# A change to a kernel

A Trainium2 kernel in raw Bass for eight cores. Each change is traced through the code before it is run; then its result is given, and at the end why.

## The inputs

From the reference program:

~~~python
D_MODEL = 1024
BATCH = 16
SEQ = 2048
DEPTH = 2
EPS = 1e-6
POOL_WINDOWS = (2, 4, 8, 16)
POOL_GROUPS = 4
POOL_DH = D_MODEL // 8
POOL_WIDTH = POOL_GROUPS * POOL_DH
CONV_WIDTH = D_MODEL // 2
CONV_K = 3
AB_IN = POOL_WIDTH + 3 * CONV_WIDTH
AB_OUT = POOL_WIDTH + CONV_WIDTH
SGU_CHUNK = 128
SGU_GROUPS = 4
SGU_DH = D_MODEL // 8
SGU_WIDTH = SGU_GROUPS * SGU_DH
SB_HEADS = 8
SB_DH = 64
SB_WIDTH = SB_HEADS * SB_DH
SB_BLOCK = 128
CD_IN = 2 * SGU_WIDTH + 3 * SB_WIDTH
CD_OUT = SGU_WIDTH + SB_WIDTH
D_FF = 4 * D_MODEL
N_AB = (DEPTH + 1) // 2
N_CD = DEPTH // 2
kernel_name = 'hybrid_pool_conv_sgu_stickbreak_trunk'
def setup_inputs(seed: int = 0) -> dict:
    key = jax.random.key(seed)
    ks = jax.random.split(key, 20)
    nrm = jax.random.normal
    f32 = jnp.float32
    res_scale = 1.0 / math.sqrt(2 * DEPTH)
    return {
        'x': nrm(ks[0], (BATCH, SEQ, D_MODEL), f32),
        'mix_norm_g': 1.0 + 0.01 * nrm(ks[1], (DEPTH, D_MODEL), f32),
        'mlp_norm_g': 1.0 + 0.01 * nrm(ks[2], (DEPTH, D_MODEL), f32),
        'ab_w_in': nrm(ks[3], (N_AB, D_MODEL, AB_IN), f32) * D_MODEL ** -0.5,
        'pool_w': nrm(ks[4], (N_AB, POOL_GROUPS, POOL_DH, POOL_DH), f32) * POOL_DH ** -0.5,
        'pool_scale': 1.0 + 0.02 * nrm(ks[5], (N_AB, POOL_GROUPS, POOL_DH), f32),
        'conv_w': nrm(ks[6], (N_AB, CONV_K, CONV_WIDTH), f32) * CONV_K ** -0.5,
        'conv_b': 0.01 * nrm(ks[7], (N_AB, CONV_WIDTH), f32),
        'ab_w_out': nrm(ks[8], (N_AB, AB_OUT, D_MODEL), f32) * AB_OUT ** -0.5 * res_scale,
        'cd_w_in': nrm(ks[9], (N_CD, D_MODEL, CD_IN), f32) * D_MODEL ** -0.5,
        'sgu_norm_g': 1.0 + 0.01 * nrm(ks[10], (N_CD, SGU_WIDTH), f32),
        'sgu_norm_b': 0.01 * nrm(ks[11], (N_CD, SGU_WIDTH), f32),
        'sgu_w': nrm(ks[12], (N_CD, SGU_GROUPS, SGU_CHUNK, SGU_CHUNK), f32) * SGU_CHUNK ** -0.5,
        'sgu_b': 1.0 + 0.01 * nrm(ks[13], (N_CD, SGU_GROUPS, SGU_CHUNK), f32),
        'cd_w_out': nrm(ks[14], (N_CD, CD_OUT, D_MODEL), f32) * CD_OUT ** -0.5 * res_scale,
        'mlp_w1': nrm(ks[15], (DEPTH, D_MODEL, D_FF), f32) * D_MODEL ** -0.5,
        'mlp_w2': nrm(ks[16], (DEPTH, D_FF, D_MODEL), f32) * D_FF ** -0.5 * res_scale,
        'final_norm_g': 1.0 + 0.01 * nrm(ks[17], (D_MODEL,), f32),
    }
~~~

## The kernel

This version passes the check below. Parts that the changes do not touch are left out, as marked.

~~~python
import contextlib
import numpy as np
import concourse.bass as bass
import concourse.mybir as mybir
from concourse.bass_utils import run_bass_kernel_spmd
F32 = mybir.dt.float32
BF16 = mybir.dt.bfloat16
AF = mybir.ActivationFunctionType
ALU = mybir.AluOpType
NCORES = 8
SEQ = 2048
D = 1024
NSEQ = 2
EPS = 1e-6
RING = 16
HT = 1024
NT = 2
NST = 10
NW = 2
NWT = 8
NB1 = 108
NB2 = 72
NBLK = NB1 + NB2
NCF = 128
ZB = (0, 1, 2)
NRMB = (3, 4)
DB = (5, 6, 7)
MIXW = 0.35
AVLAG = 10
def _blk(W, col0):
    return np.ascontiguousarray(
        W[:, col0:col0 + 128].reshape(8, 128, 128).transpose(1, 0, 2)).reshape(128, 1024)
def _mov(W, col0):
    m = np.ascontiguousarray(
        W[:, col0:col0 + 512].reshape(8, 128, 512).transpose(1, 0, 2)).reshape(128, 4, 1024)
    return [np.ascontiguousarray(m[:, i]) for i in range(4)]
def _mlp_blocks(inp, l):
    w1 = inp["mlp_w1"][l]
    w2 = inp["mlp_w2"][l]
    out = []
    for p in range(2):
        for j in range(16):
            out.append(_blk(w1, (p * 16 + j) * 128))
        for c in range(8):
            for q in range(2):
                r0 = p * 2048 + q * 1024
                out.append(_blk(w2[r0:r0 + 1024], c * 128))
    return out
def _prep_weights(inp):
# ... lines 50 to 73 left out
    def col8(v):
        return v.reshape(8, 128).T
# ... lines 76 to 90 left out
    cg = np.concatenate([
        np.tile(inp["sgu_norm_g"][0].reshape(1, 512), (128, 1)),
        np.tile(inp["sgu_norm_b"][0].reshape(1, 512), (128, 1)),
        np.tile(inp["sgu_b"][0].reshape(1, 512), (128, 1)),
# ... lines 95 to 101 left out
    tril = np.tile((j <= k).astype(np.float32), (1, 4))
    sg = np.concatenate([wT, tril], axis=1).astype(np.float32)
    return dict(wblk=wblk, cf=cf, cb=cb, sg=sg, cg=cg)
class Port:
    def __init__(self, eng, sem):
        self.eng = eng
        self.sem = sem
        self.seen = {}
    def wait_ge(self, name, v):
        if v > self.seen.get(name, 0):
            self.eng.wait_ge(self.sem[name], v)
            self.seen[name] = v
class Plan:
    def __init__(self):
# ... lines 116 to 119 left out
        self.pend = []
        self.blk_next = self.blk_use = self.blk_done = 0
        self.bank_rr = 0
        self.bank_out = [None] * 3
        self.nst = self.nfree = self.nsq = self.nrm = self.nvb = 0
        self.st_end = [[] for _ in range(NST)]
        self.vb_end = [0] * 4
        self.sq_end = [0] * 4
        self.rm_end = [[], []]
        self.slot_end = [0] * RING
        self.slot_use = [0] * RING
        self.h_in = [[None] * NT for _ in range(8)]
        self.h_out = [[[] for _ in range(NT)] for _ in range(8)]
        self.xn_v = [[("xn", 0)] * 8 for _ in range(NT)]
        self.xn_mm = [0] * NT
        self.xn_st = [None] * NT
        self.xn_out = [[None] * 8 for _ in range(NT)]
        self.hid_out = [[None] * 8 for _ in range(NT)]
        self.cg_end = []
        self.mix_v = [[None] * 16 for _ in range(NT)]
        self.mix_mm = [0] * NT
        self.mix_cs = [0] * NT
        self.mixer_pl = 0
        self.q_v = [[0] * NT for _ in range(4)]
        self.k_v = [[0] * 4 for _ in range(4)]
        self.V_v = [0] * 16
        self.hsp_v = {}
        self.md = {}
        self.unit = 0
        self.qslot = 3
        self.q_end = [0] * 4
        self.w_end = [0] * NWT
        self.w_own = [None] * NWT
    def up(self, name, by=1):
        self.n[name] = self.n.get(name, 0) + by
        return self.n[name]
    def now(self, name):
        return self.n.get(name, 0)
    def put(self, k, **f):
        f["k"] = k
        self.steps.append(f)
        return f
    def later(self, d, fn, key=None):
        self.pend.append((self.tick + d, self.seq, key, fn))
        self.seq += 1
    def _go(self, item):
        self.pend.remove(item)
        item[3]()
    def step(self):
        self.tick += 1
        while True:
            due = [p for p in self.pend if p[0] <= self.tick]
            if not due:
                break
            self._go(min(due, key=lambda p: p[:2]))
    def need(self, key):
        while any(p[2] == key for p in self.pend):
            self._go(min(self.pend, key=lambda p: p[:2]))
    def prefetch(self, upto=None, after=None):
        while self.blk_next < min(self.blk_done + RING, len(self.blk_seq)) and (upto is None or self.blk_next < upto):
            gb = self.blk_next
            if gb == 2:
                self.put("ldcb", after=after)
            slot = gb % RING
            self.slot_use[slot] = self.up(("ring", slot), 16)
            self.put("ldw", slot=slot, b=self.blk_seq[gb], after=after, mm=self.slot_end[slot])
            self.blk_next += 1
    def take(self, n):
        if self.blk_use + n > self.blk_next:
            self.need("ldw")
        gb = self.blk_use
        self.blk_use += n
        assert self.blk_use <= self.blk_next, (self.blk_use, self.blk_next, self.blk_done)
        return [((gb + i) % RING, self.slot_use[(gb + i) % RING]) for i in range(n)]
    def release(self, n=1):
        def go():
            self.blk_done += n
            self.prefetch()
        self.later(2, go, "ldw")
    def open_bank(self):
        b = self.bank_rr
        self.bank_rr = (b + 1) % 3
        return dict(bank=DB[b], free=self.bank_out[b], slot_b=b)
    def dense(self, k, by, of, t, slots, bank=None, half=None, **f):
        b = bank or self.open_bank()
        mm = self.now("mm") + 1 if half == 0 else self.up("mm")
        for sl, _ in slots:
            self.slot_end[sl] = mm
        need = None
        if of == "xn":
            need = list(self.xn_v[t])
            self.xn_mm[t] = mm
        elif of == "mix":
            need = self.mix_v[t][8:16] if half == 1 else self.mix_v[t][0:8]
            self.mix_mm[t] = mm
        g = self.put(k, bank=b["bank"], free=b["free"], of=of, t=t, slots=slots, need=need, mm=mm, half=half, **f)
        if half != 0:
            g["ev"] = self.up(by)
            self.bank_out[b["slot_b"]] = (by, g["ev"])
        return g
    def stile(self):
        i = self.nst
        self.nst = (i + 1) % NST
        return i
    def rtile(self):
        i = self.nfree
        self.nfree = (i + 1) % 3
        return 7 + i
    def setup(self):
        self.put("ones")
        self.up("cst", 1 + NW)
        for c in range(8):
            self.load_x(0, 0, c, 0, ("sp", "act")[c % 2])
            if c == 1:
                self.put("ldcf")
        for gb in range(RING):
            self.prefetch(gb + 1, after=5 if gb < 2 else 7)
        for c in range(8):
            self.load_x(0, 0, c, 1, "sp", wring=5)
        self.put("ldsg")
    def load_cg(self):
        self.up("cg", 16)
        self.put("ldcg", diff=2 * self.unit)
    def setup_late(self):
        self.load_cg()
        self.put("wmt")
        self.wmt_v = self.up("pl")
    def load_x(self, s, f, c, t, eng="sp", wring=None):
        self.h_in[c][t] = (("h", c, t), self.up(("h", c, t), 16))
        self.put("ldx", s=s, f=f, c=c, t=t, eng=eng, wring=wring, out=self.h_out[c][t])
        self.h_out[c][t] = []
    def load_h(self, s, f, c, t):
        self.h_in[c][t] = (("h", c, t), self.up(("h", c, t), 16))
        self.put("ldh", s=s, f=f, c=c, t=t, out=self.h_out[c][t], hs=self.hsp_v[s, f, c, t])
        self.h_out[c][t] = []
    def spill_h(self, s, f, c, t):
        v = self.up(("hs", c, t), 16)
        self.hsp_v[s, f, c, t] = v
        dev = self.h_in[c][t]
        self.later(3, lambda: self.put("sph", s=s, f=f, c=c, t=t, dev=dev), ("ld", c, t))
        self.h_out[c][t] = self.h_out[c][t] + [(("hs", c, t), v)]
    def load_next(self, nxt, c, t):
        if nxt is None:
            return
        kind, s, f = nxt
        if kind == 1:
            self.load_x(s, f, c, t, "act")
        else:
            self.load_h(s, f, c, t)
    def load_mix(self, s, f, t):
        self.later(4, lambda: self._load_mix(s, f, t), ("mx", t))
    def _load_mix(self, s, f, t):
        v = self.up(("mx", t), 16)
        self.put("ldm", s=s, f=f, t=t, mm=self.mix_mm[t], cs=self.mix_cs[t], md=[self.md[s, f, c, t] for c in (0, 4, 5, 6, 7)])
        self.mix_v[t][0:8] = [(("mx", t), v)] * 8
    def store_xn(self, t):
        v = self.up(("xs", t), 16)
        xn = self.xn_v[t][7]
        self.later(3, lambda: self.put("stx", t=t, xn=xn))
        self.xn_st[t] = (("xs", t), v)
    def load_xn(self, t):
        v = self.up(("xl", t), 16)
        self.put("ldn", t=t, mm=self.xn_mm[t], xs=self.xn_st[t])
        self.xn_v[t] = [(("xl", t), v)] * 8
    def norm_sum(self, c, t, d=1, lag=2):
# ... lines 285 to 287 left out
        m = self.nrm % 2
        self.need(("ld", c, t))
        def square():
            i = self.nsq % 4
# ... lines 292 to 294 left out
            sq = self.up("sq")
            self.put("square", c=c, t=t, i=i, h=self.h_in[c][t], one=one0)
            def summ():
                one = self.up("one")
                self.put("sum", c=c, i=i, sq=sq, m=m, free=self.rm_end[m])
                if c == 7:
                    self.put("rms", m=m, one=one, ln=self.up("ln"))
                    self.rms_v = self.up("rms")
                    self.rms_m = m
            self.later(lag, summ, key)
        self.later(d, square, key)
    def norm_apply(self, t, gcol, final=None, nxt=None, every=2, spill=False):
        self.need(("sum", t))
        rms, m = self.rms_v, self.rms_m
        ends = []
        self.rm_end[m] = ends
        def apply(k):
            g = gcol + k
            if final is None:
                v = ("xn", self.up("xn"))
                xs = [e for e in (self.xn_st[t], self.xn_out[t][k]) if e]
                self.put("apply", c=k, t=t, g=g, m=m, rms=rms, mm=self.xn_mm[t], xs=xs)
                self.xn_v[t][k] = v
                self.h_out[k][t] = self.h_out[k][t] + [v]
            else:
                place = "h" if nxt is None or nxt[0] == 1 else ("xn" if k < 4 else "hid")
                v = ("fin", self.up("fin"))
                e = (("out", k, t), self.up(("out", k, t), 16))
                w = self.put("final", c=k, t=t, g=g, m=m, rms=rms, s=final[0], f=final[1], fin=v[1], place=place,
                             mm=max(self.xn_mm[t], self.mix_mm[t]))
                self.later(2, lambda: self.put("store", c=k, t=t, s=w["s"], f=w["f"], fin=w["fin"], place=place), ("ld", k, t))
                self.h_out[k][t] = self.h_out[k][t] + [e if place == "h" else v]
                if place == "xn":
                    self.xn_out[t][2 * k] = self.xn_out[t][2 * k + 1] = e
                elif place == "hid":
                    self.hid_out[t][2 * k - 8] = self.hid_out[t][2 * k - 7] = e
            if k == 7:
                ends.append(v)
                if spill:
                    self.store_xn(t)
            late = 9 + k // every if final is not None and place == "h" else 3
            self.later(late, lambda: self.load_next(nxt, k, t), ("ld", k, t))
        for k in range(8):
            self.later(1 + k // every, (lambda k: (lambda: apply(k)))(k), ("xn", t))
    def out_proj(self, before=None, after=None, order=tuple(range(8))):
        slots = self.take(8)
        for t in range(NT):
            if before is not None:
                before(t)
            self.need(("mx", t))
            for c in range(8):
                self.need(("ld", c, t))
                g = self.dense("res", "dev", "mix", t, [slots[c]], c=c, order=order, h=self.h_in[c][t])
                self.h_in[c][t] = ("dev", g["ev"])
# ... lines 349 to 352 left out
                yield 1
            after(t)
    def mlp(self, gcol, fin, after, reload=False):
        for p in range(2):
            slots = self.take(16)
            for t in range(NT):
                self.need(("xn", t))
                free = self.mix_mm[t]
                cs = self.mix_cs[t]
                for j in range(16):
                    r = self.rtile()
                    by_act = j % 2 == 1
                    g = self.dense("up", "aev", "xn", t, [slots[j]], c=j, r=r, rfree=self.st_end[r], mix=free, cs=cs,
                                   by_act=by_act, pl=self.mixer_pl, ho=self.hid_out[t][j - 8] if j >= 8 else None)
                    self.mix_v[t][j] = v = ("hia", self.up("hia")) if by_act else ("hid", self.up("hid"))
                    self.st_end[r] = [v]
                    self.step()
# ... lines 370 to 372 left out
            if p == 1 and reload:
                self.later(3, lambda: self.load_xn(0))
                self.later(5, lambda: self.load_xn(1))
            slots = self.take(16)
            for t in range(NT):
# ... lines 378 to 390 left out
                if p == 1:
                    after(t)
        for i in range(7):
            self.st_end[i] = [("mm", self.now("mm"))]
    def mixer0(self, s, f):
        slots = self.take(16)
        for t in range(NT):
            self.need(("xn", t))
            head = f == 0 and t == 0
            free = self.mix_mm[t]
# ... lines 401 to 428 left out
                def pooled(a=a, src=src, tmp=tmp, g=g, head=head, vi=vi, pl=pl2, s1=s1, s2=s2, t=t, free=free, cs=cs):
                    pb0 = self.now("pb")
                    pb = self.up("pb", 3 if head else 1)
                    self.put("pooled", a=a, src=src, tmp=tmp, g=g, head=head, vi=vi, pl=pl, pb=pb0, mm=self.vb_end[vi])
                    for x in (a, s1, s2):
                        self.st_end[x] = [("pb", pb), ("pl", pl)]
                    def poolmm():
                        m = self.dense("pm", "aev", "pb", t, [], vi=vi, g=g, pb=pb, mix=free, cs=cs)
                        self.vb_end[vi] = m["mm"]
                        self.mix_v[t][g] = ("aev", m["ev"])
                    self.later(5, poolmm, ("m0", t))
# ... lines 440 to 452 left out
    def d1a(self, s, f, first, nxt, spill):
# ... lines 454 to 464 left out
        yield from self.mixer0(s, f)
        yield from self.out_proj(before=lambda t: self.need(("m0", t)), after=lambda t: self.later(3, lambda: self.norm_apply(t, 8), ("xn", t)),
                                 order=(4, 3, 5, 2, 6, 1, 7, 0))
        def fin(c, t):
            self.norm_sum(c, t)
            self.spill_h(s, f, c, t)
        def after(t):
            self.later(3, lambda: self.norm_apply(t, 16, nxt=nxt, spill=spill), ("xn", t))
            if spill:
                self.load_mix(nxt[1], nxt[2], t)
        yield from self.mlp(8, fin, after)
    def p1(self, s, f, nxt, loaded=False):
        uv = [[0] * 4 for _ in range(NT)]
        vnb_v = [0] * 4
        def sgu(n, st, vi):
            t = n // 4
            g = self.dense("sg", "dev", "vnb", t, [], n=n, st=st, vi=vi, pl=vnb_v[vi], u=max(uv[t]), wmt=self.wmt_v, cg=cg)
            sg = self.up("sg")
            self.vb_end[vi] = g["mm"]
            self.st_end[st] = [("sg", sg)]
            if n % 4 == 3:
                v = self.up(("cs", t), 16)
                self.mix_cs[t] = v
                self.put("stc", s=s, f=f, t=t, sg=sg)
                self.md[s, f, 0, t] = (("cs", t), v)
        def v(slots, n):
# ... lines 491 to 494 left out
            self.nvb += 1
            st0 = self.now("bn")
            self.up("bn", 3)
            pw = self.up("pl")
            self.dense("v", "aev", "xn", t, slots, n=n, st=st, vi=vi, rfree=self.st_end[st], bn=st0, mm0=self.vb_end[vi])
            self.step()
            def norm2():
                vn = self.up("vn")
                p0 = self.now("pl")
                vnb_v[vi] = self.up("pl", 2)
                self.put("norm2", st=st, vi=vi, pw=pw, vn=vn, pl=p0, mm=self.vb_end[vi], cg=cg)
            self.later(1, norm2, "sgu")
            self.later(5, lambda: sgu(n, st, vi), "sgu")
        self.nvt = 0
        cg = self.now("cg")
        slots = self.take(12)
        for t in range(NT):
            if not loaded:
                self.need(("xn", t))
            free = self.mix_mm[t]
            cs = self.mix_cs[t]
            for m in range(4):
                for j in (2 * m, 2 * m + 1):
                    if j < 4:
                        uv[t][j] = self.dense("u", "aev", "xn", t, [slots[j]], c=j, mix=free, cs=cs)["ev"]
                        self.step()
                        if t == 1:
                            self.release()
                    else:
                        a = j - 4
                        self.q_v[a][t] = self.dense("q", "aev", "xn", t, [slots[4 + j]], a=a, ds=self.now(("ds", a, t)))["ev"]
                        self.step()
                    yield 1
# ... lines 528 to 531 left out
        for t in range(NT):
            for a in range(4):
# ... lines 534 to 546 left out
                if t == 0 and a == 3:
                    self.need("sgu")
                    for i in range(3):
                        self.st_end[i] = [("sg", self.now("sg")), ("pl", self.now("pl"))]
                    if nxt[0] == 2:
                        for tt in range(NT):
                            self.load_mix(nxt[1], nxt[2], tt)
                    else:
                        self.later(2, lambda: self.norm_apply(0, 0), ("xn", 0))
        self.release(4)
        if nxt[0] == 1:
            self.later(2, lambda: self.norm_apply(1, 0), ("xn", 1))
    def d2(self, s, f, nxt, then):
        yield from self.out_proj(after=lambda t: self.later(3, lambda: self.norm_apply(t, 24), ("xn", t)))
        def fin(c, t):
            self.norm_sum(c, t)
        def after(t):
            self.later(3, lambda: self.norm_apply(t, 32, final=(s, f), nxt=nxt), ("xn", t))
            if then is not None:
                self.need("att" if t == 1 else "none")
                self.load_mix(then[0], then[1], t)
        yield from self.mlp(24, fin, after, reload=nxt is not None and nxt[0] == 1)
        if nxt is None:
            self.need(("xn", 0))
            self.need(("xn", 1))
    def attention(self, s, f):
        units = []
        for t in range(NT):
            for a in range(4):
                for i in range(4):
                    qb = 8 * f + 4 * t + i
                    for ck in range(qb // 4, -1, -1):
                        units.append(dict(t=t, a=a, i=i, qb=qb, ck=ck, first=ck == qb // 4, last=ck == 0,
                                          w=(qb % 4 + 1) * 128 if ck == qb // 4 else 512))
        gone = (("pl", self.now("pl")), ("sg", self.now("sg")))
        state = dict(chain=dict(u=[], av=None))
        def slot(k):
# ... lines 584 to 588 left out
            if x["first"]:
                L = ck + 1
# ... lines 591 to 594 left out
            qfree = self.q_end[q]
            self.q_end[q] = 2 * (n + 1) + (0 if x["last"] else 2)
            state["chain"]["u"].append(x)
            chain = state["chain"]
            nkb = x["w"] // 128
            self.put("z", qv=self.q_v[a][t], kv=self.k_v[a][ck], **x)
            def scan():
                self.put("scan", qfree=qfree, gone=gone, **x)
            def diff():
                self.put("diff", **x)
            def turn():
                slot = n % NWT
                x["tr"] = self.up(("tr", slot), 16)
                if self.w_end[slot] is None:
                    self.w_own[slot]["av"]()
                self.put("turn", av=self.w_end[slot], **x)
                self.w_end[slot] = None
                self.w_own[slot] = chain
            def av():
                if not chain["u"]:
                    return
                vv = max(self.V_v[0:x["qb"] + 1])
                g = self.dense("av", "aev", "wt", t, [], chain=list(chain["u"]), a=a, qb=x["qb"], i=x["i"], vv=vv)
                self.av_mm = g["mm"]
                for y in chain["u"]:
                    self.w_end[y["n"] % NWT] = g["mm"]
                if x["i"] == 3:
                    v = self.up(("ds", a, t), 16)
                    self.put("std", s=s, f=f, a=a, t=t, aev=g["ev"])
                    self.md[s, f, 4 + a, t] = (("ds", a, t), v)
                chain["u"] = []
            self.later(1, scan, "att")
            self.later(2, diff, "att")
            self.later(3, turn, "att")
            if k == len(units) - 1 and (s, f) != (1, 1):
                self.later(5, self.load_cg, "att")
            if x["last"]:
                chain["av"] = av
                self.later(AVLAG, av, "att")
                state["chain"] = dict(u=[], av=None)
            assert nkb
        return len(units), slot
    def make(self):
        A, B = 0, 1
        one, two = list(range(NB1)), list(range(NB1, NBLK))
        self.blk_seq = one + one + one[:88] + two + one[88:] + one + two * 3
        self.av_mm = 0
        self.setup()
        def window(gens, total, att):
            n, done, k = 0, 0, 0
            if att is not None:
                n, slot = self.attention(*att)
            for gen in gens:
                for w in gen:
                    done += w
                    while k < n and k < n * done / total:
                        slot(k)
                        k += 1
            assert k == n, (k, n, done)
            self.need("att")
        d1w, d2w = 32 * MIXW + 144, 144
        window([self.d1a(A, 0, True, (1, A, 1), False), self.p1(A, 0, (1, A, 1), False)], 1, None)
        window([self.d1a(A, 1, False, (1, B, 0), False)], d1w - AVLAG - 5, (A, 0))
        window([self.p1(A, 1, (1, B, 0), False)], 1, None)
        window([self.d1a(B, 0, False, (2, A, 0), True), self.d2(A, 0, (1, B, 1), None)], d1w + d2w - AVLAG - 5, (A, 1))
        window([self.p1(B, 0, (1, B, 1), True)], 1, None)
        window([self.d1a(B, 1, False, (2, A, 1), False)], d1w - AVLAG - 5, (B, 0))
        window([self.p1(B, 1, (2, A, 1), False)], 1, None)
        window([self.d2(A, 1, (2, B, 0), (B, 0)), self.d2(B, 0, (2, B, 1), (B, 1))], 2 * d2w - AVLAG - 15, (B, 1))
        window([self.d2(B, 1, None, None)], 1, None)
        while self.pend:
            self._go(min(self.pend, key=lambda p: p[:2]))
        assert self.blk_use == len(self.blk_seq), (self.blk_use, len(self.blk_seq))
        return self
class Builder:
    def __init__(self):
        nc = self.nc = bass.Bass("TRN2", target_bir_lowering=False)
        self.xT = nc.dram_tensor("xT", [NSEQ, D, SEQ], F32, kind="ExternalInput").ap()
        self.wblk = nc.dram_tensor("wblk", [NBLK, 128, 1024], F32, kind="ExternalInput").ap()
        self.cf_d = nc.dram_tensor("cf", [128, NCF], F32, kind="ExternalInput").ap()
        self.cb_d = nc.dram_tensor("cb", [128, 1024], F32, kind="ExternalInput").ap()
        self.sg_d = nc.dram_tensor("sg", [128, 1024], F32, kind="ExternalInput").ap()
        self.cg_d = nc.dram_tensor("cg", [128, 1536], F32, kind="ExternalInput").ap()
        self.oT = nc.dram_tensor("oT", [NSEQ, D, SEQ], F32, kind="ExternalOutput").ap()
        self.hsp = nc.dram_tensor("hsp", [NSEQ, 2, 128, 8, HT], F32, kind="Internal").ap()
        self.mixd = nc.dram_tensor("mixd", [NSEQ, 2, 128, 8, HT], BF16, kind="Internal").ap()
        self.xnd = nc.dram_tensor("xnd", [128, 8, HT], BF16, kind="Internal").ap()
        self.off = 16512
        self.lim = 229344
        self._alloc()
        self.plan = Plan().make()
    def sb(self, name, shape, dt, off=None):
        n = 1
        for s in shape[1:]:
            n *= s
        nbytes = n * (4 if dt == F32 else 2)
        nbytes = (nbytes + 31) // 32 * 32
        if off is None:
            off = self.off
            self.off += nbytes
            assert self.off <= self.lim, (name, self.off)
        return self.nc.alloc_sbuf_tensor_at(name, list(shape), dt, offset=off)
    def _alloc(self):
        nc = self.nc
        sb = self.sb
        self.hT = sb("hT", [128, 8, HT], F32)
        xn_off = self.off
        self.xn = sb("xn", [128, 8, HT], BF16)
        self.xnf = sb("xnf", [128, 8, HT // 2], F32, off=xn_off)
        hid_off = self.off
        self.hid = sb("hid", [128, 16, HT], BF16)
        self.hidf = sb("hidf", [128, 16, HT // 2], F32, off=hid_off)
        self.wring = sb("wring", [128, RING, 1024], BF16)
        kT_off = self.off
        self.kT = sb("kT", [128, 4, SEQ], BF16)
# ... lines 710 to 724 left out
        self.Q = [sb("Q%d" % h, [128, 2049], F32) for h in range(2)]
        self.cg = sb("cgs", [128, 1536], F32, off=q_off)
        self.W = [sb("W%d" % i, [128, 1024], BF16) for i in range(NW)]
        self.WT = [sb("WT%d" % i, [128, 8, 128], BF16) for i in range(NWT)]
        self.sgst = sb("sgst", [128, 1024], F32, off=kT_off)
        ps = [nc.alloc_psum_tensor("ps%d" % i, [128, 1024], F32) for i in range(4)]
        self.bank = [ps[i // 2][:, (i % 2) * 512:(i % 2) * 512 + 512] for i in range(8)]
    def final_tile(self, w):
        c, t = w["c"], w["t"]
        if w["place"] == "h":
            return self.hT[:, c, t * 512:(t + 1) * 512].rearrange("p (a b) -> p a b", a=2)
        if w["place"] == "xn":
            return self.xnf[:, 2 * c:2 * c + 2, t * 256:(t + 1) * 256]
        return self.hidf[:, 2 * c:2 * c + 2, t * 256:(t + 1) * 256]
    def tensor(self, eng, sem):
        P = Port(eng, sem)
        bank, wring, xn, hid = self.bank, self.wring, self.xn, self.hid
        P.wait_ge("cst", 1)
        for w in self.plan.steps:
            k = w["k"]
            if k in ("xb", "gc", "a", "gb", "res", "up", "down", "u", "q", "kk"):
                out = bank[w["bank"]]
                ts = slice(w["t"] * 512, (w["t"] + 1) * 512)
                half = w["half"]
                if w["free"]:
                    P.wait_ge(*w["free"])
                slot, v = w["slots"][0]
                P.wait_ge(("ring", slot), v)
                order = w.get("order", tuple(range(8)))
                src, c0 = (xn, 0) if w["of"] == "xn" else (hid, 8 if half == 1 else 0)
                for i, c in enumerate(order):
                    P.wait_ge(*w["need"][c])
                    ins = eng.matmul(out, lhsT=wring[:, slot, c * 128:(c + 1) * 128], rhs=src[:, c0 + c, ts],
                                     start=(i == 0 and half != 1), stop=(i == 7 and half != 0))
                if half != 0:
                    ins.then_inc(sem["mm"], 1)
            elif k in ("v", "V"):
                out = bank[w["bank"]]
                ns = slice(w["n"] * 128, (w["n"] + 1) * 128)
                if w["free"]:
                    P.wait_ge(*w["free"])
                for c in range(8):
                    slot, v = w["slots"][c // 2]
                    P.wait_ge(("ring", slot), v)
                    P.wait_ge(*w["need"][c])
                    ins = eng.matmul(out, lhsT=xn[:, c, ns], rhs=wring[:, slot, (c % 2) * 512:(c % 2) * 512 + 512],
                                     start=(c == 0), stop=(c == 7))
                ins.then_inc(sem["mm"], 1)
            elif k == "pm":
                P.wait_ge(*w["free"])
                P.wait_ge("pb", w["pb"])
                P.wait_ge("cb", 16)
                g = w["g"]
                eng.matmul(bank[w["bank"]], lhsT=self.cb[:, g * 128:(g + 1) * 128], rhs=self.vb[w["vi"]][:, :],
                           start=True, stop=True).then_inc(sem["mm"], 1)
            elif k == "sg":
                P.wait_ge(*w["free"])
                P.wait_ge("pl", max(w["pl"], w["wmt"]))
                out, vnb = bank[w["bank"]], self.vb[w["vi"]]
                for g in range(4):
                    gs = slice(g * 128, (g + 1) * 128)
                    ins = eng.matmul(out[:, gs], lhsT=vnb[:, gs], rhs=self.wmt[:, gs], start=True, stop=True,
                                     skip_group_check=True)
                ins.then_inc(sem["mm"], 1)
            elif k == "sum":
                c = w["c"]
                if c == 0:
                    for e in w["free"]:
                        P.wait_ge(*e)
                P.wait_ge("sq", w["sq"])
                eng.matmul(bank[NRMB[w["m"]]], lhsT=self.ones[:], rhs=self.sq[w["i"]][:], start=(c == 0), stop=(c == 7),
# ... lines 796 to 808 left out
            elif k == "av":
# ... lines 810 to 812 left out
                for x in chain:
                    P.wait_ge(("tr", x["n"] % NWT), x["tr"])
                for x in chain:
                    nkb = x["w"] // 128
                    for kb in range(nkb):
                        b = x["ck"] * 4 + kb
                        rows = 127 if b == w["qb"] else 128
                        for h in range(2):
                            ins = eng.matmul(out[h * 64:(h + 1) * 64, 0:128],
                                             lhsT=self.V[0:rows, b, a * 128 + h * 64:a * 128 + (h + 1) * 64],
                                             rhs=self.WT[x["n"] % NWT][0:rows, h * nkb + kb, :],
                                             start=(x["first"] and kb == 0), stop=(x["last"] and kb == nkb - 1),
                                             skip_group_check=True)
                ins.then_inc(sem["mm"], 1)
    def scalar(self, eng, sem):
        P = Port(eng, sem)
        bank, st, hid, hT, cf = self.bank, self.st, self.hid, self.hT, self.cf
        def clear(ends):
            for e in ends or ():
                P.wait_ge(*e)
        for w in self.plan.steps:
# ... lines 834 to 953 left out
            elif k == "z":
                for h in range(2):
                    m = 2 * w["n"] + h
                    zb = bank[ZB[m % 3]][:, 0:w["w"]]
                    P.wait_ge("z", m + 1)
                    eng.activation(out=zb, in_=zb, func=AF.Sigmoid, scale=-1.0).then_inc(sem["keep"], 1)
    def vector(self, eng, sem):
        P = Port(eng, sem)
        bank, st, hid, cf, hT, st6 = self.bank, self.st, self.hid, self.cf, self.hT, self.st6
        past = self.cb[:, 512:1024]
        def clear(ends):
            for e in ends or ():
                P.wait_ge(*e)
        for w in self.plan.steps:
# ... lines 968 to 992 left out
            elif k == "pooled":
# ... lines 994 to 1003 left out
                if w["head"]:
                    P.wait_ge("pb", v + 1)
                    eng.tensor_tensor(out=pb[:, 0:16], in0=tmp[:, 0:16], in1=a[:, 16:32],
                                      op=ALU.subtract).then_inc(sem["pb"], 1)
            elif k == "gb":
                i, t = w["i"], w["t"]
                P.wait_ge("mm", max(w["mm"], w["mix"]))
# ... lines 1011 to 1014 left out
            elif k == "res" or (k == "down" and w["half"] == 1):
# ... lines 1016 to 1018 left out
                eng.tensor_tensor(out=h, in0=bank[w["bank"]], in1=h, op=ALU.add).then_inc(sem["dev"], 1)
            elif k == "up" and not w["by_act"]:
                r, t = st[w["r"]], w["t"]
                P.wait_ge("mm", w["mix"])
# ... lines 1023 to 1071 left out
            elif k == "scan":
# ... lines 1073 to 1077 left out
                for h in range(2):
                    m = 2 * w["n"] + h
                    Q = self.Q[h]
                    P.wait_ge("keep", m + 1)
                    if w["first"]:
                        seen, start = past[:, 512 - width:512], 1.0
                    else:
                        P.wait_ge("scan", m - 1)
                        seen, start = past[:, 0:1].to_broadcast([128, width]), Q[:, q + width:q + width + 1]
                    eng.tensor_tensor_scan(out=Q[:, q:q + width][:, ::-1], data0=bank[ZB[m % 3]][:, 0:width][:, ::-1],
                                           data1=seen[:, ::-1] if w["first"] else seen, initial=start, op0=ALU.mult,
                                           op1=ALU.max).then_inc(sem["scan"], 1)
    def gpsimd(self, eng, sem):
        P = Port(eng, sem)
        st, cf, st6 = self.st, self.cf, self.st6
        def clear(ends):
            for e in ends or ():
                P.wait_ge(*e)
        for w in self.plan.steps:
            k = w["k"]
            if k == "ldcb":
                P.wait_ge(("h", w["after"], 0), 16)
                eng.dma_start(out=self.cb[:], in_=self.cb_d).then_inc(sem["cb"], 16)
            elif k == "ldw":
                if w["after"] is not None:
                    P.wait_ge(("h", w["after"], 0), 16)
                P.wait_ge("mm", w["mm"])
                eng.dma_start(out=self.wring[:, w["slot"], :], in_=self.wblk[w["b"]]).then_inc(sem["ring", w["slot"]], 16)
            elif k == "wmt":
                P.wait_ge("sgst", 16)
                eng.tensor_tensor(out=self.wmt[:], in0=self.sgst[:, 0:512], in1=self.sgst[:, 512:1024],
                                  op=ALU.mult).then_inc(sem["pl"], 1)
            elif k == "halo":
                u, a, i, g = st[w["u"]], st[w["a"]], w["i"], w["g"]
                clear(w["ufree"])
                clear(w["afree"])
                if w["head"]:
                    eng.memset(u[:, 0:2], 0.0).then_inc(sem["pl"], 1)
                    eng.memset(a[:, 0:16], 0.0).then_inc(sem["pl"], 1)
                else:
                    eng.tensor_copy(out=u[:, 0:2], in_=self.hc[:, i, :]).then_inc(sem["pl"], 1)
                    eng.tensor_copy(out=a[:, 0:16], in_=self.hp[:, g, :]).then_inc(sem["pl"], 1)
            elif k == "gc":
                P.wait_ge("dev", w["ev"])
                P.wait_ge("pl", w["pl"] - 1)
                eng.tensor_copy(out=self.hc[:, w["i"], :], in_=st[w["u"]][:, 512:514]).then_inc(sem["pl"], 1)
            elif k == "a":
                a, g, p = st[w["a"]], w["g"], w["pl"]
                clear(w["s1free"])
                clear(w["s2free"])
                P.wait_ge("aev", w["ev"])
                P.wait_ge("pl", p)
                src, d, lo = a, 1, 0
                for j in range(g + 1):
                    dst = st[w["s1"]] if j % 2 == 0 else st[w["s2"]]
                    lo += d
                    if j:
# ... lines 1135 to 1155 left out
            elif k == "diff":
                n, q, width = w["n"], w["q"] * 512, w["w"]
                W = self.W[n % NW]
                wide = width - 1 if w["first"] else width
                if n >= NW:
                    P.wait_ge(("tr", (n - NW) % NWT), 16 * ((n - NW) // NWT + 1))
                else:
                    P.wait_ge("cst", 1 + NW)
                for h in range(2):
                    Q = self.Q[h]
                    P.wait_ge("scan", 2 * n + h + 1)
                    eng.tensor_tensor(out=W[:, h * width:h * width + wide], in0=Q[:, q + 1:q + 1 + wide], in1=Q[:, q:q + wide],
                                      op=ALU.subtract).then_inc(sem["diff"], 1)
    def sync(self, eng, sem):
        P = Port(eng, sem)
        hT = self.hT
        for w in self.plan.steps:
            k = w["k"]
            if k == "ldcf":
                eng.dma_start(out=self.cf[:], in_=self.cf_d).then_inc(sem["cf"], 16)
            elif k == "ldsg":
                eng.dma_start(out=self.sgst[:], in_=self.sg_d).then_inc(sem["sgst"], 16)
            elif k == "ldcg":
                P.wait_ge("diff", w["diff"])
                eng.dma_start(out=self.cg[:], in_=self.cg_d).then_inc(sem["cg"], 16)
            elif k == "ldx" and w["eng"] == "sp":
                c, t = w["c"], w["t"]
                tok = w["f"] * HT + t * 512
                if w["wring"] is not None:
                    P.wait_ge(("ring", w["wring"]), 16)
                for e in w["out"]:
                    P.wait_ge(*e)
                eng.dma_start(out=hT[:, c, t * 512:(t + 1) * 512],
                              in_=self.xT[w["s"], c * 128:(c + 1) * 128, tok:tok + 512]).then_inc(sem["h", c, t], 16)
            elif k == "turn":
                n, width = w["n"], w["w"]
                P.wait_ge("diff", 2 * n + 2)
                P.wait_ge("mm", w["av"])
                eng.dma_start_transpose(out=self.WT[n % NWT][:, 0:2 * width // 128, :],
                                        in_=self.W[n % NW][:, 0:2 * width]).then_inc(sem["tr", n % NWT], 16)
        for c in range(8):
            for t in range(NT):
                P.wait_ge(("out", c, t), self.plan.now(("out", c, t)))
    def build(self):
        nc = self.nc
        names = ["cst", "mm", "one", "z", "aev", "sq", "ln", "rms", "keep", "dev", "hid", "hia", "xn", "fin", "scan", "diff",
                 "cnv", "pb", "bn", "vn", "sg", "pl", "cb", "cf", "cg", "sgst"]
        names += [("ring", i) for i in range(RING)] + [("tr", i) for i in range(NWT)]
        names += [(x, c, t) for x in ("h", "hs", "out") for c in range(8) for t in range(NT)]
        names += [(x, t) for x in ("mx", "cs", "xs", "xl") for t in range(NT)]
        names += [("ds", a, t) for a in range(4) for t in range(NT)]
        with contextlib.ExitStack() as es:
            sem = {n: es.enter_context(nc.semaphore("s_" + "_".join(str(x) for x in (n if isinstance(n, tuple) else (n,)))))
                   for n in names}
            block = es.enter_context(nc.Block())
            block.tensor(lambda e: self.tensor(e, sem))
            block.scalar(lambda e: self.scalar(e, sem))
            block.vector(lambda e: self.vector(e, sem))
            block.gpsimd(lambda e: self.gpsimd(e, sem))
            block.sync(lambda e: self.sync(e, sem))
        return nc
_CACHE = {}
def kernel(**inputs):
    x = np.asarray(inputs["x"], np.float32)
    wts = _prep_weights({k: np.asarray(v, np.float32) for k, v in inputs.items() if k != "x"})
    if "nc" not in _CACHE:
        _CACHE["nc"] = Builder().build()
    nc = _CACHE["nc"]
    in_maps = []
    for c in range(NCORES):
        xs = np.ascontiguousarray(x[c * NSEQ:(c + 1) * NSEQ].transpose(0, 2, 1))
        m = {"xT": xs}
        m.update(wts)
        in_maps.append(m)
    res = run_bass_kernel_spmd(nc, in_maps, core_ids=list(range(NCORES)))
# ... lines 1231 to 1235 left out
~~~

## The check

Each version is built for the chip and then run in the instruction-level simulator with its race detector on. The run must end, and the outputs must be finite and agree with the reference within bounds. A version can fail by a data race, a semaphore race, a deadlock, NaN or inf, wrong values, a read of memory that it has not written, or a refusal by the build. The simulator fills memory that was never written with NaN and refuses most reads of bytes that still belong to an earlier tile. The race detector takes semaphore waits and drains, with what follows from them, as order. Queue order serves between TensorE's matmuls and transposes, except in the row-tile case below; on another engine it does not order a compute instruction's write after an earlier compute instruction's read, whatever the distance. It also counts as data races, when nothing orders them, two engines on one PSUM bank and 32-partition quadrant, reads included; two matmuls from different row tiles of one tiling mode into one bank and quadrant; and two Pool instructions in which different Q7 cores both read or both write the same 16 partitions, the cores being counted from each operand's start partition. A wait on an engine's compute instruction covers its earlier compute instructions. Most reads of SBUF or PSUM bytes last written under another tensor's name are refused, padding included.

## Change 1, to the kernel above

~~~diff
--- before.py
+++ after.py
@@ -144,6 +144,7 @@
         self.k_v = [[0] * 4 for _ in range(4)]
         self.V_v = [0] * 16
         self.hsp_v = {}
+        self.kept = {}
         self.md = {}
         self.unit = 0
         self.qslot = 3
@@ -181,9 +182,20 @@
             if gb == 2:
                 self.put("ldcb", after=after)
             slot = gb % RING
-            self.slot_use[slot] = self.up(("ring", slot), 16)
-            self.put("ldw", slot=slot, b=self.blk_seq[gb], after=after, mm=self.slot_end[slot])
+            self.need(("stw", slot))
+            b = self.blk_seq[gb]
+            kept = self.kept.get(b)
+            name = ("rk" if kept else "ring", slot)
+            ring = self.up(name, 16)
+            self.slot_use[slot] = (name, ring)
+            self.put("ldk" if kept else "ldw", slot=slot, b=b, after=after, mm=self.slot_end[slot], kept=kept,
+                     ws=self.now(("ws", slot)))
+            if not kept:
+                self.later(8, lambda b=b, slot=slot, ring=ring: self.keep(b, slot, ring), ("stw", slot))
             self.blk_next += 1
+    def keep(self, b, slot, ring):
+        self.put("stw", b=b, slot=slot, ring=ring)
+        self.kept[b] = (("ws", slot), self.up(("ws", slot), 16))
     def take(self, n):
         if self.blk_use + n > self.blk_next:
             self.need("ldw")
@@ -678,6 +690,7 @@
         self.oT = nc.dram_tensor("oT", [NSEQ, D, SEQ], F32, kind="ExternalOutput").ap()
         self.hsp = nc.dram_tensor("hsp", [NSEQ, 2, 128, 8, HT], F32, kind="Internal").ap()
         self.mixd = nc.dram_tensor("mixd", [NSEQ, 2, 128, 8, HT], BF16, kind="Internal").ap()
+        self.wkeep = nc.dram_tensor("wkeep", [NBLK, 128, 1024], BF16, kind="Internal").ap()
         self.xnd = nc.dram_tensor("xnd", [128, 8, HT], BF16, kind="Internal").ap()
         self.off = 16512
         self.lim = 229344
@@ -749,7 +762,7 @@
                 if w["free"]:
                     P.wait_ge(*w["free"])
                 slot, v = w["slots"][0]
-                P.wait_ge(("ring", slot), v)
+                P.wait_ge(*v)
                 order = w.get("order", tuple(range(8)))
                 src, c0 = (xn, 0) if w["of"] == "xn" else (hid, 8 if half == 1 else 0)
                 for i, c in enumerate(order):
@@ -765,7 +778,7 @@
                     P.wait_ge(*w["free"])
                 for c in range(8):
                     slot, v = w["slots"][c // 2]
-                    P.wait_ge(("ring", slot), v)
+                    P.wait_ge(*v)
                     P.wait_ge(*w["need"][c])
                     ins = eng.matmul(out, lhsT=xn[:, c, ns], rhs=wring[:, slot, (c % 2) * 512:(c % 2) * 512 + 512],
                                      start=(c == 0), stop=(c == 7))
@@ -1102,6 +1115,7 @@
                 if w["after"] is not None:
                     P.wait_ge(("h", w["after"], 0), 16)
                 P.wait_ge("mm", w["mm"])
+                P.wait_ge(("ws", w["slot"]), w["ws"])
                 eng.dma_start(out=self.wring[:, w["slot"], :], in_=self.wblk[w["b"]]).then_inc(sem["ring", w["slot"]], 16)
             elif k == "wmt":
                 P.wait_ge("sgst", 16)
@@ -1187,6 +1201,14 @@
                     P.wait_ge(*e)
                 eng.dma_start(out=hT[:, c, t * 512:(t + 1) * 512],
                               in_=self.xT[w["s"], c * 128:(c + 1) * 128, tok:tok + 512]).then_inc(sem["h", c, t], 16)
+            elif k == "stw":
+                P.wait_ge(("ring", w["slot"]), w["ring"])
+                eng.dma_start(out=self.wkeep[w["b"]], in_=self.wring[:, w["slot"], :]).then_inc(sem["ws", w["slot"]], 16)
+            elif k == "ldk":
+                P.wait_ge(*w["kept"])
+                P.wait_ge(("ws", w["slot"]), w["ws"])
+                P.wait_ge("mm", w["mm"])
+                eng.dma_start(out=self.wring[:, w["slot"], :], in_=self.wkeep[w["b"]]).then_inc(sem["rk", w["slot"]], 16)
             elif k == "turn":
                 n, width = w["n"], w["w"]
                 P.wait_ge("diff", 2 * n + 2)
@@ -1200,7 +1222,7 @@
         nc = self.nc
         names = ["cst", "mm", "one", "z", "aev", "sq", "ln", "rms", "keep", "dev", "hid", "hia", "xn", "fin", "scan", "diff",
                  "cnv", "pb", "bn", "vn", "sg", "pl", "cb", "cf", "cg", "sgst"]
-        names += [("ring", i) for i in range(RING)] + [("tr", i) for i in range(NWT)]
+        names += [(x, i) for x in ("ring", "rk", "ws") for i in range(RING)] + [("tr", i) for i in range(NWT)]
         names += [(x, c, t) for x in ("h", "hs", "out") for c in range(8) for t in range(NT)]
         names += [(x, t) for x in ("mx", "cs", "xs", "xl") for t in range(NT)]
         names += [("ds", a, t) for a in range(4) for t in range(NT)]
~~~

### Trace

1. The hunks, in order.
 - `__init__`: adds `self.kept = {}`.
 - `prefetch`: adds `need(("stw", slot))`, chooses the name `ring` or `rk`, makes `slot_use` a (name, value) pair, puts `ldk` or `ldw`, and queues `keep` 8 ticks on. `keep` puts `stw` and records `(("ws", slot), value)`.
 - Builder: adds DRAM `wkeep` [180,128,1024] BF16.
 - `tensor`: two waits become `P.wait_ge(*v)`.
 - gpsimd: `ldw` gains a wait on `ws`.
 - sync: gains `stw` (wring to wkeep) and `ldk` (wkeep to wring).
 - `names`: 16 `rk` and 16 `ws` semaphores.

2. Names and legality. The first two lists hold 16 + 10 = 26 names. `ring` and `tr` give 24, `h/hs/out` 48, `mx/cs/xs/xl` 8 and `ds` 8, so 114 before and 146 after. The Trainium skill's overview gives 256 semaphores per core, of which some are reserved. No SBUF is added. Both new DMAs move BF16 [128,1024] to BF16 [128,1024], so neither casts, and the DMA page forbids a cast only on the sync and scalar path. The FP32-to-BF16 cast stays in `ldw` on gpsimd.

3. Is any old-style pair left? `take` returns `(slot, slot_use[slot])`, now `(slot, ((name, slot), v))`. `dense` unpacks `for sl, _ in slots`. The two printed consumers in `tensor` use `*v`: the one-slot kinds (`xb` to `kk`) and `v`/`V`. `pm` and `av` pass an empty list. The initial 0 in `slot_use` is not reached, because `take` asserts `blk_use <= blk_next`.

4. First trips. At tick 0 blocks 0 to 15 go to slots 0 to 15, `kept.get(b)` is None, and each `ldw` carries mm 0 and ws 0, so those waits fall away. Each `ring` reaches 16. At tick 8, or earlier under a `need`, `stw` for slot 0 waits `("ring", 0)` at 16, reads wring slot 0 and raises `("ws", 0)` by 16. Block 16 later reloads slot 0: its `ldw` waits `slot_end[0]` and `ws` 16. Matmul readers and the storing DMA have then both finished before the overwrite.

5. Middle trip. `blk_seq` is `one + one + ...`, NB1 = 108, so gb 108 is block 0 again, in slot 108 % 16 = 12. `kept[0]` is `(("ws", 0), 16)`. `ldk` waits that, which means wkeep[0] has landed, then `("ws", 12)` at its current value, then `mm`. It raises `("rk", 12)` to 16, and the matmul waits exactly that name. The values are the same BF16 rounding, made once by the casting load. Blocks of `two` first appear after `one[:88]`, take the `ldw` path, and are kept for the `two * 3` that follows.

6. Can `kept` miss a store or store a block twice? A repeat of a block is at least 72 positions on (`two * 3`), while `keep` runs 8 ticks after the load and by force before the slot is reused. So each block is stored once, and no `ldk` reads an unwritten row of wkeep.

7. `need` inside `prefetch` is re-entrant: `gb` is taken first, `need` may run a pending release, and that calls `prefetch` with the same `blk_next`. Would the outer call then go on with a stale `gb`? It requires an `stw` for the slot still pending when the slot is reloaded. In `mlp`, with up starting at tick U, t = 1 releases slot j near U+16+j and the next block loads about U+18+j. Printed up has one `step` per dense; down's steps and releases (378 to 390) are left out. If down also steps at least once per block pair and releases in t = 1, the tightest slot, 15, loads near U+33 and is reloaded near U+50, against 8 ticks for `keep`.

8. Other phases: the 4 blocks fetched by the last `release(4)` of `p1` sit 16 positions ahead, at the end of the 16 that `mixer0` takes, and `mixer0` runs both t before they go. `out_proj` releases blocks whose successors belong to a later 16-slot phase. Early forcing by `need` picks the smallest due tick, so `keep` at load+8 runs ahead of a later release. The stale-`gb` path is therefore not shown to be reached; the hidden steps leave a small remainder.

9. Semaphore races. `ring` of a slot rises next only in an `ldw` behind the mm of matmuls that waited the earlier value. `rk` is the same on sync. `ws` rises next only after a new `ring`, whose `ldw` waited the old `ws`. No two increments of one semaphore are in flight together, which the DMA page warns about. Where a slot passes from `ring` to `rk`, `mm` carries the earlier load's landing, so write-after-write is ordered too.

10. Deadlock. Sync now blocks on `ring`, `mm` and `ws` ahead of `turn`. Each wait names a step put earlier: `stw` waits an `ldw` put 8 ticks before, `ldk` waits `slot_end` and an older `stw`, `ldw` waits an `stw` that `need` forced before it. A half = 0 dense records `now + 1`, the next counted matmul; release comes after its pair if the hidden lines follow the slot order. All engines walk `steps` in one order, so waits point backwards. At setup the t = 1 `ldx` waits `("ring", 5)`, loaded by gpsimd after `("h", 7, 0)`, which comes from the scalar queue, so no cycle there either.

11. Traffic beside `turn`. `stw` and `ldk` are plain DMAs beside DMA transposes on SP. The DMA page says that a transpose next to ordinary DMAs needs nothing. `turn` touches W and WT, not wring.

12. Weighing. The riskiest new access is `ldk` overwriting a wring slot from another queue than before; `P.wait_ge("mm", w["mm"])` with `P.wait_ge(("ws", w["slot"]), w["ws"])` closes it, and `P.wait_ge(*w["kept"])` closes its DRAM read. The residue is the re-entrant `need`, which the tick counts keep idle. The forecast is that the version runs through with correct values.

Verdict before the run: it passes the check (chance of passing: 87 in 100).

### Result

The version passed the check. It also gave the right result on a Trainium2 chip.

## Why change 1 passed

A near version failed with a data race:

~~~text
RaceCondition: Single-core race (core 0)
WRITE(wkeep) without proper synchronization with prior op WRITE(wkeep) that updates s_ws_9 to 64, but this WRITE only waited on s_ws_9 >= 48. Both are SDMA packets (numbered per (queue, engine) ring, over the whole run, in the order their producers registered them): prior is packets on HWDGE queue of SP (qSPDynamicHW) engines 0,1,2,3,4,5,6,7,8,9,10,11,12,13,14,15 (#71 on engine 0); current is packets on HWDGE queue of SP (qSPDynamicHW) engines 0,1,2,3,4,5,6,7,8,9,10,11,12,13,14,15 (#72 on engine 0): same ring (engine 0), but no packet from #71 up to (not including) #72 carries DMB or WB, and a [cut]
[cut]
~~~

From that version to this one (the hunks that bear on the fault; 4 others are left out):

~~~diff
--- before.py
+++ after.py
@@ -184,11 +184,13 @@
             slot = gb % RING
             self.need(("stw", slot))
-            ring = self.slot_use[slot] = self.up(("ring", slot), 16)
             b = self.blk_seq[gb]
             kept = self.kept.get(b)
+            name = ("rk" if kept else "ring", slot)
+            ring = self.up(name, 16)
+            self.slot_use[slot] = (name, ring)
             self.put("ldk" if kept else "ldw", slot=slot, b=b, after=after, mm=self.slot_end[slot], kept=kept,
                      ws=self.now(("ws", slot)))
             if not kept:
-                self.later(8, lambda: self.keep(b, slot, ring), ("stw", slot))
+                self.later(8, lambda b=b, slot=slot, ring=ring: self.keep(b, slot, ring), ("stw", slot))
             self.blk_next += 1
     def keep(self, b, slot, ring):
~~~

The easiest place to break is the delayed store. `prefetch` loops, so one call can queue several `keep` callbacks that run up to 8 ticks later. The passing line binds each one at creation: `lambda b=b, slot=slot, ring=ring: self.keep(b, slot, ring)`. Every first-loaded block therefore gets one `stw` into its own `wkeep` row, from its own slot and `ring` count, and `kept[b]` names that store.

The near version wrote `lambda: self.keep(b, slot, ring)`. Python closures read the variables when they run, so callbacks from one `prefetch` call that queued several blocks would all store the last block of the loop. The message fits: two WRITEs of `wkeep` on the SP queue, the prior raising `s_ws_9` to 64, the current having waited only `s_ws_9 >= 48`. The prior store is slot 9's. Each store writes one whole row of `wkeep`, so two that overlap write the same row, which is what two callbacks with one shared binding do. Distinct bindings never write a row twice.

The near version also let gpsimd's `ldw` and sync's `ldk` both raise `ring`; this one gives `ldk` its own `rk`, and the matmul waits by the stored name with `P.wait_ge(*v)`. The message does not speak of that part.

Slot reuse is held by `self.need(("stw", slot))` and the `ws` and `mm` waits before each reload.

The trace in hindsight. The forecast was right. Steps 4, 5 and 6 decided it: one store per block, the reload behind `ws` and `mm`, the `wkeep` read behind `kept`. Step 6 reached "each block is stored once" without naming the default arguments on which it depends.

Step 6's "at least 72 positions on (`two * 3`)" holds. Blocks 0 to 87 start at positions 0, 108, 216 and 396, block 88 stands at 88, 196, 376 and 484, and `two` starts at 304, 504, 576 and 648, so the gaps are 108, 180, 200 and 72.

Step 8 is false for one call: after the last `p1`, `(B, 1)`, comes `d2` and not `mixer0`, so the four blocks fetched by its `release(4)` lie in `two`. They are already kept and come by `ldk`, which queues no `keep`, so the conclusion is unharmed.

Steps 7, 8 and 10 rested on left-out releases; the pass settles their doubts in the simulator, and the stated chip result agrees.

To carry over. When a loop queues callbacks that run later, check that each binds its loop values when it is made, and that a DMA store's row, slot and semaphore count all come from that binding.
